# A change to a kernel

A Trainium2 kernel in Tile. Each change is traced through the code before it is run; then its result is given, and at the end why.

## The inputs

From the reference program:

~~~python
D_MODEL = 1024
BATCH = 1
SEQ = 512
DEPTH = 2
ATTN_WIDTH = D_MODEL // 2
RNN_WIDTH = D_MODEL - ATTN_WIDTH
DIFF_HEAD_DIM = 64
N_DIFF_HEADS = ATTN_WIDTH // (2 * DIFF_HEAD_DIM)
V_HEAD_DIM = 2 * DIFF_HEAD_DIM
ROT_DIM = DIFF_HEAD_DIM // 4
ROPE_THETA = 500000.0
LRU_BLOCK = 64
N_LRU_BLOCKS = RNN_WIDTH // LRU_BLOCK
CONV_WIDTH = 4
LRU_C = 8.0
D_FF = 4 * D_MODEL
PLE_DIM = 256
Q_BLOCK = 128
EPS = 1e-6
IN_WIDTH = 3 * ATTN_WIDTH + 2 * RNN_WIDTH
GRID_W = 64
CTX_LEN = 256
N_MIXERS = 3
F32 = jnp.float32
M_EXPAND = 2
M_DI = M_EXPAND * D_MODEL
M_HEADDIM = 64
M_NH = M_DI // M_HEADDIM
M_NG = 8
M_HPG = M_NH // M_NG
M_NS = 128
M_CONV_W = 5
M_CHUNK = 128
M_CONV_CH = M_DI + 2 * M_NG * M_NS
M_IN = M_DI + M_CONV_CH + 2 * M_NH
A_HEADDIM = 64
A_NH = D_MODEL // A_HEADDIM
A_NKV = 4
A_REP = A_NH // A_NKV
A_W = A_NH * A_HEADDIM
A_KW = A_NKV * A_HEADDIM
A_IN = 2 * A_W + 2 * A_KW
A_QBLOCK = 128
ROPE_BASE = 10000.0
S_DI = D_MODEL
S_GROUP = 16
S_NG = S_DI // S_GROUP
def setup_inputs(seed=0):
    out = dict(first_inputs(seed))
    for name, value in second_inputs(seed + 1).items():
        if name != "x":
            out[name + "_2"] = value
    return out
def setup_inputs(seed=0):
    import zlib
    import numpy as np
    out = dict(_drawn_inputs(seed))
    spreads = {}
    factors = {'lam_q': 4.287,
     'b_gate_a': 8.0,
     'b_gate_x': 8.0,
     'g_ple': 7.429,
     'ctx_2': 4.517,
     'norm_w_2': 6.307,
     'final_norm_w_2': 23.142,
     'm_conv_b_2': 7.127,
     'm_d_2': 200.0,
     'm_norm_w_2': 8.0,
     'a_q_norm_2': 8.0,
     'a_k_norm_2': 8.0}
    for name, (base, spread) in spreads.items():
        noise = np.random.default_rng([zlib.crc32(name.encode()), seed]).standard_normal(out[name].shape)
        drawn = base * np.exp(spread * noise) if base else spread * noise
        out[name] = jnp.asarray(drawn.astype(out[name].dtype))
    for name, factor in factors.items():
        out[name] = (out[name] * factor).astype(out[name].dtype)
    return out
~~~

## The kernel

This version passes the check below. Parts that the changes do not touch are left out, as marked.

~~~python
import math
from contextlib import ExitStack
from collections import deque
from itertools import chain, cycle, islice
import numpy as np
import concourse.bacc as bacc
import concourse.bass as bass
import concourse.tile as tile
from concourse import mybir
F32 = mybir.dt.float32
# ... lines 11 to 16 stand in the diff
PSUM = bass.MemoryType.PSUM
DRAM = bass.MemoryType.DRAM
S = 512
D = 1024
KT = D // 128
EPS = 1e-6
NEG = -1e30
TWO_PI_A = 6.28125
TWO_PI_B = 1.93500518798828125e-3
TWO_PI_C = 2 * math.pi - TWO_PI_A - TWO_PI_B
ROUND = 12582912.0
class Weights:
# ... lines 29 to 33 left out
    def _load(self):
        i = self.nload
        kk, mm, srcs = self.specs[i]
        raw = self.pool.tile([128, kk, mm], F32, name="wraw", tag="wraw", bufs=3)
        for m0, src in srcs:
            self.nc.sync.dma_start(raw[:, :, m0:m0 + src.shape[2]], src)
        self.raw[i] = raw
        self.nload += 1
    def _split(self):
        i = self.nsplit
        kk, mm, _ = self.specs[i]
        raw = self.raw.pop(i)
        hi = self.pool.tile([128, kk, mm], F32R, name="whi", tag="whi", bufs=2)
        lo = self.pool.tile([128, kk, mm], F32R, name="wlo", tag="wlo", bufs=2)
        self.nc.scalar.activation(hi, raw, AF.Copy)
        self.nc.gpsimd.tensor_sub(lo, raw, hi)
        self.parts[i] = (hi, lo)
# ... lines 51 to 63 left out
def run(steps):
    for _ in steps:
        pass
def weave(main, side, per):
    due = 0.0
    for _ in main:
# ... lines 70 to 73 left out
def block(w, k0, kk, m0, mm):
    return w[k0 * 128:(k0 + kk) * 128, m0:m0 + mm].rearrange("(k p) m -> p k m", p=128)
class Net:
    def __init__(self, tc, t, ctx):
        self.tc, self.nc, self.t = tc, tc.nc, t
        nc = self.nc
        self.cst = ctx.enter_context(tc.tile_pool(name="cst", bufs=1))
        self.wp = ctx.enter_context(tc.tile_pool(name="wp", bufs=1))
        self.xp = ctx.enter_context(tc.tile_pool(name="xp", bufs=1))
        self.sm = ctx.enter_context(tc.tile_pool(name="sm", bufs=2))
# ... lines 84 to 88 left out
    def bank(self, use):
        i = next(self.uses[use])
        pool, n = (self.psa if 3 < i < 8 else self.psb), 512 if i < 8 else 1024
        return pool.tile([128, n], F32, name="bank%d" % i, tag="bank%d" % i)
# ... lines 93 to 101 left out
    def mmb(self):
        return self.bank("mm")
    def aux(self):
        return self.bank("aux")
    def consts(self):
        nc, t = self.nc, self.t
        idx = self.xp.tile([128, 128], I32, name="idx", tag="sq", bufs=2)
        nc.gpsimd.iota(idx, pattern=[[1, 128]], base=0, channel_multiplier=-1)
        self.ident = self.cst.tile([128, 128], F32, name="ident")
        nc.vector.tensor_scalar(self.ident, idx, 0.0, None, op0=OP.is_equal)
        self.ident_b = self.cst.tile([128, 128], BF16, name="ident_b")
        nc.vector.tensor_copy(self.ident_b, self.ident)
        self.mask = self.cst.tile([128, 128], BF16, name="mask")
        nc.vector.tensor_scalar(self.mask, idx, 0.0, NEG, op0=OP.is_gt, op1=OP.mult)
# ... lines 116 to 119 left out
    def col(self, name, j=0):
        o = self.t["col_at"][name] + j
        return self.cols[:, o:o + 1]
    def rsqrt(self, ss, n, scale):
        v = self.sm.tile([128, n], F32, name="rs_v", tag="rs_v%d" % n)
        self.nc.vector.tensor_scalar(v, ss, scale, EPS, op0=OP.mult, op1=OP.add)
        return self.newton(v, n)
    def newton(self, v, n, pool=None):
        nc = self.nc
        sh = self.sm.tile([128, n], I32, name="rs_s", tag="rs_s%d" % n)
        nc.vector.tensor_scalar(sh, v.bitcast(I32), 1, None, op0=OP.logical_shift_right)
        y = (pool or self.sm).tile([128, n], F32, name="rs_y", tag="rs_y%d" % n)
        nc.vector.tensor_scalar(y.bitcast(I32), sh, -1.0, float(0x5F3759DF), op0=OP.mult, op1=OP.add)
        a = self.sm.tile([128, n], F32, name="rs_a", tag="rs_a%d" % n)
        for i in range(3):
            nc.vector.scalar_tensor_tensor(a, y, -0.5, y, op0=OP.mult, op1=OP.mult)
            nc.vector.tensor_mul(a, a, v)
            nc.vector.scalar_tensor_tensor(y, a, 1.5, y, op0=OP.add, op1=OP.mult)
        return y
    def sums(self, *accs):
        self.accs = [(pool.tile([128, S], F32, name="acc", tag=tag, bufs=1), gain) for pool, tag, gain in accs]
    def square(self, k, h):
        nc = self.nc
        for acc, gain in self.accs:
            sq = self.xp.tile([128, S], F32, name="sq", tag="sq", bufs=2) if k else acc
            self.square_by = nc.scalar.activation(sq, h, AF.Square, scale=self.col(gain, k) if gain else 1.0)
            if k:
                nc.vector.tensor_add(acc, sq, acc)
    def norm(self, h, gain):
        nc = self.nc
        hi, lo = [], []
        for k in range(KT):
            g = self.col(gain, k)
            xh = self.xp.tile([128, S], F32R, name="xh", tag="xh%d" % k)
            xl = self.xp.tile([128, S], F32R, name="xl", tag="xl%d" % k)
            nc.scalar.activation(xh, h[k], AF.Copy, scale=g)
            nc.vector.scalar_tensor_tensor(xl, h[k], g, xh, op0=OP.mult, op1=OP.subtract)
            hi.append(xh)
            lo.append(xl)
        return hi, lo
    def colsums(self, *accs):
        pc, i = self.aux(), 0
        for acc in accs:
# ... lines 163 to 166 left out
    def stats(self, acc, scale, pool=None):
# ... lines 168 to 170 left out
    def spread(self, rc, n, pool=None):
        nc = self.nc
        pb = self.aux()
        dg = self.xp.tile([128, 4, 128], F32, name="dg", tag="sq", bufs=2)
# ... lines 175 to 180 left out
    def mm3(self, out, lh, ll, rh, rl, start, stop):
        mm = self.nc.tensor.matmul
        mm(out, lh, rh, start=start, stop=False)
        mm(out, lh, rl, start=False, stop=False)
        mm(out, ll, rh, start=False, stop=stop)
    def channels(self, hi, lo, kks, evac, nm=2):
# ... lines 187 to 210 left out
    def tokens(self, blocks, evac):
        ps = [self.mmb() for _ in blocks]
        nb = len(blocks)
        for c in range(4):
# ... lines 215 to 217 left out
            for n, (j, i) in enumerate(order):
                hi, lo, b = blocks[i]
# ... lines 220 to 290 left out
        nc.vector.reduce_sum(dots, lq, axis=AX)
# ... lines 292 to 310 left out
    def softplus(self, x, n, sign, pool):
        nc = self.nc
        mk = lambda nm: pool.tile([x.shape[0], n], F32, name="sp_" + nm, tag="sp_%s%d" % (nm, n))
        e, s, s2, p = mk("e"), mk("s"), mk("s2"), mk("p")
# ... lines 315 to 401 left out
        for _ in steps:
# ... lines 403 to 410 left out
        for _, j in order:
            next(parts[j][0], None)
            yield
    def rope_out(self, mp, b, p, rc, parts):
        nc = self.nc
        if b % 2:
            tok = self.xp.tile([128, 8, 64], F32, name="tok", tag="sq", bufs=2)
        else:
            tok = mp.tile([128, 8, 64], F32, name="tok", tag="tok", bufs=2)
# ... lines 420 to 422 left out
        cs = self.cos[:, b, None, :].to_broadcast([128, 8, 8])
# ... lines 424 to 430 left out
        def turn():
            pt = self.aux().rearrange("p (h q) -> p h q", h=4)
# ... lines 433 to 439 left out
    def heads(self, l, mp, qk, v):
# ... lines 441 to 443 left out
        for i in range(len(units) + 3):
# ... lines 445 to 449 left out
            if 0 < i <= len(units):
                hd, b = units[i - 1]
                pe, w = done[hd, b], (b + 1) * 128
                pt = self.aux()
# ... lines 454 to 456 left out
                x = self.ap.tile([128, S], F32, name="pt", tag=("ah%d" if hd % 2 else "al%d") % (4 + b))
# ... lines 458 to 462 left out
            if i > 2 and i % 4 == 2:
                pt = self.aux()
# ... lines 465 to 468 left out
    def scores(self, l, mp, qk, b, sums):
# ... lines 470 to 473 left out
        for c in range(2):
# ... lines 475 to 477 left out
            mm = nc.tensor.matmul
# ... lines 479 to 491 left out
    def values(self, l, mp, hd, pts, v, sums):
        nc = self.nc
        po = self.aux().rearrange("p (b e) -> p b e", b=4)
        es = slice(hd * 128, (hd + 1) * 128)
        for b in range(4):
            for kb in range(b + 1):
                nc.tensor.matmul(po[:, b], pts[b][:, kb * 128:(kb + 1) * 128], v[:, kb, es], start=kb == 0, stop=kb == b)
        r0 = self.sm.tile([128, 4], F32, name="r0")
        nc.vector.reciprocal(r0, sums[:, 0])
        ss = self.sm.tile([128, 4], F32, name="ss")
        sq = mp.tile([128, 128], F32, name="osq", tag="osq", bufs=2)
        for b in range(4):
            nc.scalar.activation(sq, po[:, b], AF.Square, scale=r0[:, b:b + 1], accum_out=ss[:, b:b + 1])
        r = self.rsqrt(ss, 4, 1.0 / 128)
        nc.vector.tensor_mul(r, r, r0)
        on = mp.tile([128, 4, 128], F32, name="on")
        for b in range(4):
            nc.vector.scalar_tensor_tensor(on[:, b], po[:, b], r[:, b:b + 1], self.gsub[:, l],
                                           op0=OP.mult, op1=OP.mult)
        return on
    def split2(self, k, src, eng=None):
# ... lines 513 to 521 left out
    def recur(self, l, mp, xr, hs, gh, gl):
        nc = self.nc
        mk = lambda nm, dt=F32, bufs=1: mp.tile([128, S], dt, name="l" + nm, tag="l" + nm, bufs=bufs)
# ... lines 525 to 543 left out
            a = self.xp.tile([128, S], F32, name="la", tag="acc", bufs=1) if j % 2 else mk("a")
# ... lines 545 to 577 left out
    def mlp(self, l, h):
        nc = self.nc
        xh, xl = self.norm(h, "g_mlp%d" % l)
        _, rb = self.stats(self.accs[0][0], 1.0 / D)
        ctx = ExitStack()
        mp = ctx.enter_context(self.tc.tile_pool(name="mlp%d" % l, bufs=1))
# ... lines 584 to 610 left out
    def ple(self, l, h):
        nc, t = self.nc, self.t
        ctx = ExitStack()
        mp = ctx.enter_context(self.tc.tile_pool(name="ple%d" % l, bufs=1))
# ... lines 615 to 621 left out
        _, rb = self.stats(self.accs[0][0], 1.0 / D)
# ... lines 623 to 644 left out
    def first(self):
# ... lines 646 to 648 left out
        self.banks(mm=(4, 5, 6, 7), sc=(0, 1), aux=(2, 3))
# ... lines 650 to 652 left out
        for k in range(KT):
# ... lines 654 to 657 left out
            h.append(x)
        self.sums((self.xp, "acc", None))
# ... lines 660 to 666 left out
    def mods(self, l, mp):
        nc, t = self.nc, self.t
        c = mp.tile([128, 2, D], F32, name="mc")
        nc.scalar.dma_start(c, t["cond"].partition_broadcast(128))
        th = mp.tile([128, 2, D], F32, name="mth")
        nc.scalar.activation(th, c, AF.Tanh, scale=0.5)
        nc.vector.scalar_tensor_tensor(th, th, 1.0, c, op0=OP.add, op1=OP.mult)
        raw = self.cst.tile([128, 2, 24], F32, name="mraw", tag="mraw")
        mod = self.cst.tile([128, 2, 24], F32, name="mod%d" % l)
        for j in range(24):
            w = mp.tile([128, D], F32, name="mw", tag="mw", bufs=2)
            nc.scalar.dma_start(w, t["mod_wT"][l, j * 128:(j + 1) * 128])
            for v in range(2):
                junk = mp.tile([128, D], F32, name="mj", tag="mj", bufs=1)
                nc.vector.scalar_tensor_tensor(junk, w, 0.5, th[:, v], op0=OP.mult, op1=OP.mult,
                                               accum_out=raw[:, v, j:j + 1])
            if j == 23:
# ... lines 684 to 688 left out
                for v in range(2):
                    nc.vector.scalar_tensor_tensor(gs[:, v], mod[:, v, 8:16], 1.0, self.cols[:, o:o + 8],
                                                   op0=OP.add, op1=OP.mult)
# ... lines 692 to 696 left out
            yield
    def modulate(self, h, n, r, l, v, xh, xl, tmp, tag):
        nc = self.nc
        for k in range(KT):
# ... lines 701 to 703 left out
            nc.scalar.activation(xh[k], u, AF.Identity, bias=sh)
            nc.vector.scalar_tensor_tensor(xl[k], u, sh, xh[k], op0=OP.add, op1=OP.subtract)
    def context(self, l):
        nc, t = self.nc, self.t
        if l == 0:
            self.pool("xc", side="right")
            p = self.pool("ct", side="right")
# ... lines 711 to 715 left out
        acc = p.tile([128, 256], F32, name="acc", tag="acc")
        for k in range(KT):
            sq = p.tile([128, 256], F32, name="sq", tag="sq", bufs=2) if k else acc
            nc.scalar.activation(sq, hc[k], AF.Square)
            if k:
                nc.vector.tensor_add(acc, sq, acc)
        rc, rb = self.stats(acc, 1.0 / D, p)
# ... lines 723 to 725 left out
        if l == 0:
            self.close("ct")
    def latent0(self):
        nc = self.nc
        h = self.h
        acc, ac2 = self.accs[0][0], self.accs[1][0]
        pc = self.colsums(acc, ac2)
        v = self.sm.tile([128, 8], F32, name="v2")
        nc.vector.tensor_scalar(v[:, :4], pc[:, :4], 1.0 / D, EPS, op0=OP.mult, op1=OP.add)
        nc.vector.tensor_scalar(v[:, 4:], v[:, :4], EPS, None, op0=OP.mult)
        nc.vector.scalar_tensor_tensor(v[:, 4:], pc[:, 4:8], 1.0 / D, v[:, 4:], op0=OP.mult, op1=OP.add)
        r = self.r_first = self.newton(v, 8, self.cst)
        rb2 = self.spread(r[:, 4:], 4)
        xh = [self.xp.tile([128, S], F32R, name="xh", tag="xh%d" % k) for k in range(KT)]
        xl = [self.xp.tile([128, S], F32R, name="xl", tag="xl%d" % k) for k in range(KT)]
        self.modulate(h, S, rb2, 0, 0, xh, xl, self.xp, "sq")
        self.xlat = xh, xl
    def second_specs(self):
        t, sp = self.t, []
        w = t["m_in_w"]
        tile_ = lambda w, k0, m0: sp.append((8, 128, [(0, block(w, k0, 8, m0, 128))]))
        dt = block(w, 0, 8, 6144, 64)
        sp.append((8, 128, [(0, dt), (64, dt)]))
# ... lines 749 to 754 left out
        for ms in ((0, 1, 2), (3, 4, 5), (6, 7)):
            for half in range(2):
                for m in ms:
                    tile_(t["m_out_w"], 8 * half, 128 * m)
        w = t["a_in_w"]
        tok = lambda m0: [sp.append((2, 512, [(0, block(w, k0, 2, m0, 512))])) for k0 in (0, 2, 4, 6)]
        gate8 = lambda m0: [tile_(w, 0, 1536 + m) for m in (m0, m0 + 128)]
        gate = lambda m0: [sp.append((4, 256, [(0, block(w, k0, 4, 1536 + m0, 256))])) for k0 in (0, 4)]
        out = lambda k0, kk, mm: [sp.append((kk, mm, [(0, block(t["a_out_w"], k0, kk, m0, mm))])) for m0 in range(0, D, mm)]
        tok(1024), tok(1024), tok(0), tok(512), gate(0), gate(256), gate8(512), gate8(768)
        out(0, 4, 256), out(4, 2, 512), out(6, 1, 1024), out(7, 1, 1024)
        return sp
    def both(self, k0, ev_c, ev_l, parts, ops, last=True):
# ... lines 768 to 770 left out
        if k0 == 0:
            parts[:] = [self.mmb()]
        for k in range(8):
            self.mm3(parts[0][:, :256], wh[:, k], wl[:, k], ch[k], cl[k], k0 + k == 0, last and k == 7)
        if last:
            ev_c(parts[0][:, :256])
        yield
        if k0 == 0:
            parts.append(self.mmb())
        for k in range(8):
            self.mm3(parts[1], wh[:, k], wl[:, k], xh[k], xl[k], k0 + k == 0, last and k == 7)
            if k == 3:
                yield
        if last:
            ev_l(parts[1])
        yield
    def mamba(self):
        nc, t = self.nc, self.t
        self.close("ap", "res")
        self.banks(mm=(4, 5, 6), py=(7,), sc=(0, 1), aux=(2, 3))
        mp = self.pool("mp")
        xh, xl = self.xlat
        ops = (xh, xl, self.xch, self.xcl)
# ... lines 794 to 805 stand in the diff
            u = self.padded(mp)
            o = mp.tile([128, 770], F32, name=tag, tag=tag, bufs=bufs)
            out.append(o)
            def ev_c(p):
                nc.scalar.activation(u[:, 2:258], p, AF.Copy)
            def ev_l(p):
                nc.scalar.activation(u[:, 260:772], p, AF.Copy)
# ... lines 813 to 819 stand in the diff
                def f(p):
                    nc.scalar.activation(th[:, c], p, AF.Tanh, scale=0.5)
                    nc.vector.scalar_tensor_tensor(z[:, c], th[:, c], 1.0, p, op0=OP.add, op1=OP.mult)
                return f
            yield from self.both(0, ev(slice(0, 256)), ev(slice(256, 768)), [], ops)
        x = mp.tile([128, 768], F32, name="dx", tag="xs", bufs=4)
        ev = lambda c: lambda p: nc.scalar.activation(x[:, c], p, AF.Identity, bias=self.col("m_dt_bias"))
        run(self.both(0, ev(slice(0, 256)), ev(slice(256, 768)), [], ops))
        self.steps(mp, x)
        ssd, sz = iter(()), []
        for g in range(8):
            xs, bc = [], []
            slot = [conv(2 * g, "xs", 4, xs), conv(2 * g + 1, "xs", 4, xs), conv(16 + g, "bt", 1, bc), conv(24 + g, "ct", 2, bc)]
            if g:
                slot = [gate(sz), gate(sz)] + slot
            weave(chain(*slot), ssd, self.SSD_STEPS / 18)
            run(ssd)
            sz = []
            ssd = self.ssd(mp, g, bc, xs, sz)
        weave(chain(gate(sz), gate(sz)), ssd, self.SSD_STEPS / 6)
# ... lines 840 to 842 left out
        nc = self.nc
        u = mp.tile([128, 774], F32, name="cu", tag="cu", bufs=2)
        nc.gpsimd.memset(u[:, 0:2], 0.0)
        nc.gpsimd.memset(u[:, 258:260], 0.0)
        nc.gpsimd.memset(u[:, 772:774], 0.0)
        return u
    def conv(self, mp, tile_, u, o):
        nc = self.nc
        a = mp.tile([128, 770], F32, name="ca", tag="ca", bufs=2)
        w = lambda i: self.hcw[:, 32 * i + tile_:32 * i + tile_ + 1]
# ... lines 853 to 859 stand in the diff
        nc, t = self.nc, self.t
        tp = mp
        slots = {"e": ("xs", 4), "p": ("xs", 4), "l": ("xs", 4), "keep": ("z", 2), "a": ("z", 2), "pk": ("zt", 1)}
        mk = lambda nm: mp.tile([128, 768], F32, name="d" + nm, tag=slots[nm][0], bufs=slots[nm][1])
        e, p = mk("e"), mk("p")
        nc.vector.scalar_tensor_tensor(e, x, -1.0, x, op0=OP.mult, op1=OP.min)
        nc.scalar.activation(e, e, AF.Exp)
        q = _log1p_poly()
        nc.vector.tensor_scalar(p, e, q[-1], None, op0=OP.mult)
        for c in q[-2::-1]:
            nc.vector.scalar_tensor_tensor(p, p, c, e, op0=OP.add, op1=OP.mult)
        nc.vector.scalar_tensor_tensor(p, x, 0.0, p, op0=OP.max, op1=OP.add)
        dt = p
        a = tp.tile([128, 1], F32, name="da")
        nc.scalar.activation(a, self.col("m_a_log"), AF.Exp)
        nc.vector.tensor_scalar(a, a, -1.0, None, op0=OP.mult)
        keep = mk("keep").rearrange("p (c s) -> p c s", c=6)
        nc.gpsimd.memset(keep, 1.0)
        nc.gpsimd.memset(keep[:, :, 0:1], 0.0)
        da, la = mk("a"), mk("l")
        nc.vector.tensor_scalar(da, dt, a, None, op0=OP.mult)
        nc.vector.tensor_tensor_scan(la, keep.rearrange("p c s -> p (c s)"), da, 0.0, op0=OP.mult, op1=OP.add)
        tot = tp.tile([128, 6], F32, name="tot")
        c3 = lambda v: v.rearrange("p (c s) -> p c s", c=6)
        nc.vector.tensor_copy(tot, c3(la)[:, :, 127])
        tb = tot[:, :, None].to_broadcast([128, 6, 128])
        for r in (slice(32, 64), slice(96, 128)):
            nc.vector.tensor_sub(da[r], da[r], la[r])
            nc.vector.tensor_add(c3(la)[r], c3(da)[r], tb[r])
        ld = e
        nc.vector.tensor_scalar(ld, dt, 1e-37, None, op0=OP.max)
        nc.scalar.activation(ld, ld, AF.Ln)
# ... lines 892 to 903 stand in the diff
        nc.scalar.activation(pk[lo], da[lo], AF.Exp)
        self.tok = mp.tile([128, 6, 128], F32, name="tokf")
        for c0, n in ((0, 4), (4, 2)):
            pt = self.aux()
# ... lines 908 to 915 stand in the diff
        nc.tensor.matmul(pd[:, :384], self.ones[:64], dg.rearrange("p a b -> p (a b)"), start=True, stop=True)
        self.cdec = mp.tile([128, 6, 64], F32, name="cdec")
        nc.scalar.activation(self.cdec.rearrange("p a b -> p (a b)"), pd[:, :384], AF.Copy)
    def ssd(self, mp, g, bc, xs, sz):
        nc = self.nc
        mm = nc.tensor.matmul
# ... lines 922 to 928 stand in the diff
        xtok = mp.tile([128, 6, 256], F32, name="xtok", tag="xtok")
# ... lines 930 to 935 stand in the diff
                prev[d][b] = a
        wts, yos, pys = {}, {}, {}
        def T_x(c0):
            pt = self.aux()
            for c in range(2):
                for j in range(2):
                    nc.tensor.transpose(pt[:, (2 * c + j) * 128:(2 * c + j + 1) * 128], xs[j][:, tk(c0 + c)], self.ident)
            nc.scalar.activation(flat(xtok[:, c0:c0 + 2]), pt, AF.Copy)
        def T_b(c0, n):
            pt = self.aux()
            for c in range(n):
                nc.tensor.transpose(pt[:, c * 128:(c + 1) * 128], bt[:, tk(c0 + c)], self.ident)
            nc.scalar.activation(flat(btok[:, c0:c0 + n]), pt[:, :n * 128], AF.Copy)
        def CB(c0, n):
            p = self.aux()
# ... lines 951 to 965 stand in the diff
                    tmp = mp.tile([128, 256], F32, name="car", tag="car", bufs=1)
# ... lines 967 to 989 stand in the diff
            p = self.aux().rearrange("p (d e) -> p d e", d=2)
            ds = [d for d in range(2) if c in prev[d]]
            for d in ds:
                mm(p[:, d], ct[:, tk(c)], st[:, prev[d][c], d], start=True, stop=True)
            yo = yos[c] = mp.tile([128, 2, 256], F32, name="yo", tag="yo", bufs=2)
            for d in ds:
# ... lines 996 to 1001 stand in the diff
                pys[c0] = self.bank("py").rearrange("p (j s) -> p j s", j=2)
            py, cc = pys[c0], slice((c - c0) * 128, (c - c0) * 128 + 128)
            d0 = 0 if c in prev[0] else 1
            for j in range(2):
                for r in range(2):
                    i = 2 * j + r
                    mm(py[r * 64:(r + 1) * 64, j, cc], xtok[:, c, i * 64:(i + 1) * 64], wts[c][:, i], start=True, stop=False)
                mm(py[:, j, cc], yos[c][:, d0, j * 128:(j + 1) * 128], self.ident, start=False, stop=True)
            if c == c0:
# ... lines 1011 to 1065 stand in the diff
        Y(5)
    def mamba_out(self):
        nc, t = self.nc, self.t
        def operands(half, lat, ctx, tg):
            ops = [[pl.tile([128, n], F32R, name="yx", tag=tag % k) for k in range(KT)]
                   for pl, n, tag in ((lat, S, tg + "h%d"), (lat, S, tg + "l%d"), (ctx, 256, "xch%d"), (ctx, 256, "xcl%d"))]
            for k in range(KT):
                y = self.yst.tile([128, 768], F32, name="oy", tag="oy", bufs=2)
                nc.scalar.dma_start(y, self.y_dram[8 * half + k])
                g = self.col("m_norm_w", 8 * half + k)
                for hi, lo, v in ((ops[0][k], ops[1][k], y[:, 256:]), (ops[2][k], ops[3][k], y[:, :256])):
                    nc.scalar.activation(hi, v, AF.Copy, scale=g)
                    nc.vector.scalar_tensor_tensor(lo, v, g, hi, op0=OP.mult, op1=OP.subtract)
            return ops
        first = operands(0, self.xp, self.xc, "x")
        self.close("mp")
        self.banks(mm=(4, 5, 6, 7, 0, 1), aux=(2, 3))
# ... lines 1083 to 1087 left out
        self.sums((self.xp, "acc", None))
        parts = [[] for _ in range(8)]
# ... lines 1090 to 1098 left out
        for k in range(KT):
            nc.vector.scalar_tensor_tensor(h[k], h[k], self.col("g_final", k), rb, op0=OP.mult, op1=OP.mult)
# ... lines 1101 to 1103 left out
        def add(m, v, r, hh, n):
            def f(p):
                u = op.tile([128, S], F32, name="ou", tag="ou", bufs=2)
                nc.vector.tensor_mul(u[:, :n], p, r)
                nc.vector.scalar_tensor_tensor(hh[m], u[:, :n], self.mod[0][:, v, 16 + m:17 + m], hh[m],
                                               op0=OP.mult, op1=OP.add)
# ... lines 1110 to 1112 left out
        for ms in groups:
# ... lines 1114 to 1116 left out
            todo = [self.both(8, add(m, 1, rbc, hc, 256), add(m, 0, rb, h, S), parts[m], second) for m in ms]
# ... lines 1118 to 1124 left out
    def latent1(self):
        h = self.h
        _, rb = self.stats(self.accs[0][0], 1.0 / D)
        xh = [self.xp.tile([128, S], F32R, name="xh", tag="xh%d" % k) for k in range(KT)]
        xl = [self.xp.tile([128, S], F32R, name="xl", tag="xl%d" % k) for k in range(KT)]
        self.modulate(h, S, rb, 1, 0, xh, xl, self.xp, "sq")
        self.xlat = xh, xl
    def attention(self):
        nc, t = self.nc, self.t
        xh, xl = self.xlat
        ap = self.pool("at")
# ... lines 1136 to 1139 left out
        nc.scalar.dma_start(gn, t["qk_norm"].partition_broadcast(128))
        tabs = []
        for i in range(2):
            tb = wk.tile([128, 4, 2, 64], F32, name="tab%d" % i)
            nc.vector.tensor_mul(tb[:, :, 0], tab[:, :, 0], gn[:, i:i + 1, :].to_broadcast([128, 4, 64]))
# ... lines 1145 to 1151 left out
            tabs.append(tb)
# ... lines 1153 to 1156 left out
        def normed(src, nh, b, tb):
            sq = wk.tile([128, 8, 64], F32, name="hsq", tag="hsq", bufs=2)
            x = wk.tile([128, 8, 64], F32, name="hx", tag="hx", bufs=3)
            f = lambda v: v[:, :nh].rearrange("p h d -> p (h d)")
            nc.scalar.activation(f(x), src, AF.Copy)
            nc.scalar.activation(f(sq), src, AF.Square)
            ss = self.sm.tile([128, nh], F32, name="hss", tag="hss%d" % nh)
            nc.vector.reduce_sum(ss, sq[:, :nh], axis=AX)
            r = self.rsqrt(ss, nh, 1.0 / 64)
            o = wk.tile([128, 8, 64], F32, name="ho", tag="ho", bufs=4)
            if tb is None:
                nc.gpsimd.tensor_mul(o[:, :nh], x[:, :nh], gn[:, 1:2, :].to_broadcast([128, nh, 64]))
            else:
                nc.gpsimd.tensor_mul(o[:, :nh], x[:, :nh], tb[:, b, 0:1].to_broadcast([128, nh, 64]))
                sv = tb[:, b, 1].rearrange("p (a f d) -> p a f d", a=2, f=2)
                for a in range(2):
                    for e in range(2):
                        q = lambda v, e: v[:, :nh].rearrange("p h (a f d) -> p h a f d", a=2, f=2)[:, :, a, e]
                        nc.vector.tensor_mul(q(sq, e), q(x, 1 - e),
                                             sv[:, a, e][:, None, :].to_broadcast([128, nh, 16]))
                nc.vector.tensor_add(o[:, :nh], o[:, :nh], sq[:, :nh])
            nc.vector.tensor_mul(o[:, :nh], o[:, :nh], r[:, :, None].to_broadcast([128, nh, 64]))
            return o
        def doubled(o, h0, n):
            d = wk.tile([128, 4, 2, 64], F32, name="hd", tag="hd", bufs=2)
            nc.scalar.activation(d[:, :n], o[:, h0:h0 + n, None, :].to_broadcast([128, n, 2, 64]), AF.Copy)
            pt = self.aux()
            for i in range(n):
                nc.tensor.transpose(pt[:, i * 128:(i + 1) * 128], d[:, i].rearrange("p a d -> p (a d)"), self.ident)
            return pt
        def kv(b, p):
            nc.scalar.activation(vt[:, b], p[:, 256:], AF.Copy)
            o = normed(p[:, :256], 4, b - 2, None if b < 2 else tabs[1])
            def turn():
                src = doubled(o, 0, 4).rearrange("p (h q) -> p h q", h=4)
                s = slice(b * 128, (b + 1) * 128)
                nc.scalar.activation(kh[:, :, s], src, AF.Copy)
                nc.vector.tensor_sub(kl[:, :, s], src, kh[:, :, s])
            self.todo.append(turn)
        def queries(half):
            def ev(b, p):
                o = normed(p, 8, b, tabs[0])
                def turn(i):
                    q, s = qt[2 * half + i], slice(b * 128, (b + 1) * 128)
                    src = doubled(o, 4 * i, 4).rearrange("p (h q) -> p h q", h=4)
                    nc.scalar.activation(q[:, :, s], src, AF.Copy)
                    nc.vector.tensor_sub(q[64:, :, s], src[64:], q[64:, :, s])
# ... lines 1204 to 1206 left out
        def gate_pair(nm):
            def ev(m, p):
                g = ag.tile([128, S], F32, name="ag", tag="ag", bufs=4)
                th = ag.tile([128, S], F32, name="gth", tag="gth", bufs=1)
                nc.scalar.activation(th, p, AF.Tanh, scale=0.5)
# ... lines 1212 to 1220 left out
        self.banks(mm=(0, 1, 2, 3), aux=(6, 7))
# ... lines 1222 to 1236 left out
        self.banks(mm=(4, 5), aux=(6, 7))
# ... lines 1238 to 1242 left out
        self.banks(mm=(4,), sc=(8, 9), aux=(5, 6), py=(7,))
# ... lines 1244 to 1252 left out
        def last_part():
            ps, w = [], {k: self.w.next() for k in (6, 7)}
            def mm(k, i):
                s = slice(i * 128, (i + 1) * 128)
                self.mm3(ps[i], w[k][0][:, 0, s], w[k][1][:, 0, s], *o2[k], k == 6, k == 7)
            for i in range(8):
                ps.append(self.mmb())
                if i < 5:
                    mm(6, i)
            for i in range(8):
                if i > 4:
                    mm(6, i)
                mm(7, i)
                gate, h = self.mod[1][:, 0, 16 + i:17 + i], self.h[i]
                if i in (1, 3, 5):
                    u = wk.tile([128, S], F32, name="ou", tag="ptt", bufs=4)
                    nc.scalar.activation(u, ps[i], AF.Copy, scale=gate)
                    nc.gpsimd.tensor_add(h, u, h)
                else:
                    nc.vector.scalar_tensor_tensor(h, ps[i], gate, h, op0=OP.mult, op1=OP.add)
                self.square(i, h)
        def scores(hd, b):
            kv_ = hd // 4
            sc = self.bank("sc")
            qs = qt[kv_][:, hd % 4, b * 128:(b + 1) * 128]
            for c in (slice(0, 512), slice(512, 768)):
                nc.tensor.matmul(sc[:, c], qs, kh[:, kv_, c], start=True, stop=False)
                nc.tensor.matmul(sc[:, c], qs, kl[:, kv_, c], start=False, stop=True)
            mx = self.sm.tile([128, 1], F32, name="mx1")
            nc.vector.reduce_max(mx, sc[:, :768], axis=AX)
            nc.vector.tensor_scalar(mx, mx, -0.125, None, op0=OP.mult)
            su = self.sm.tile([128, 1], F32, name="su1")
            pe = wk.tile([128, 768], F32, name="pe2", tag="pe2", bufs=3)
            nc.scalar.activation(pe, sc[:, :768], AF.Exp, bias=mx, scale=0.125, accum_out=su)
# ... lines 1287 to 1289 left out
        def turned(pe):
            pt = wk.tile([128, 6, 128], F32, name="ptt", tag="ptt", bufs=4)
            for c0, n in ((0, 4), (4, 2)):
                pp = self.aux()
                for c in range(n):
                    nc.tensor.transpose(pp[:, c * 128:(c + 1) * 128], pe[:, (c0 + c) * 128:(c0 + c + 1) * 128], self.ident)
                dst = pt[:, c0:c0 + n].rearrange("p c q -> p (c q)")
                if n == 4:
                    nc.scalar.activation(dst, pp[:, :n * 128], AF.Copy)
                else:
                    nc.vector.tensor_copy(dst, pp[:, :n * 128])
            return pt
        def attend():
# ... lines 1303 to 1305 left out
            for i in range(len(units) + 2):
# ... lines 1307 to 1311 left out
                if i >= 3 and i % 2:
                    j, b, _ = units[i - 3]
                    if b == 0:
                        po = self.bank("py")
# ... lines 1316 to 1320 left out
                    if b == 3:
# ... lines 1322 to 1324 left out
                        lo = ag.tile([128, S], F32R, name="ol", tag="ol%d" % (j % 4))
                        nc.scalar.activation(hi, u, AF.Copy)
                        nc.vector.tensor_sub(lo, u, hi)
                        o2[j] = (hi, lo)
                yield
# ... lines 1330 to 1341 left out
        self.banks(mm=(4, 0, 1, 2, 3, 5, 6, 7), aux=(5, 6))
        self.sums((self.xp, "acc", None))
        last_part()
        self.close("wk", "at", "ag")
    def finish(self):
        nc, t = self.nc, self.t
        _, rb = self.stats(self.accs[0][0], 1.0 / D)
        with self.tc.issue_after(self.square_by.ins):
            for k in range(KT):
                nc.scalar.activation(self.h[k], self.h[k], AF.Copy, scale=self.col("final_norm", k))
# ... lines 1352 to 1354 left out
def _log1p_poly():
    x = 0.5 + 0.5 * np.cos(np.pi * (np.arange(200) + 0.5) / 200)
    c = np.polynomial.chebyshev.Chebyshev.fit(x, np.log1p(x) / x, 11, domain=[0, 1])
    p = c.convert(kind=np.polynomial.Polynomial, domain=[-1, 1]).coef
# ... lines 1359 to 1372 left out
def columns(parts):
    at, cols, n = {}, [], 0
    for name, v in parts:
        c = np.ascontiguousarray(v.reshape(-1, 128).T)
        at[name] = n
        cols.append(c)
        n += c.shape[1]
    return at, np.ascontiguousarray(np.concatenate(cols, axis=1))
def axial_tables():
    f = np.float32
    pos = np.arange(S)
    inv = f(10000.0) ** (-np.arange(0, 32, 2, dtype=f) / f(32))
    tab = np.zeros((S, 2, 2, 2, 16), f)
    for a, p in enumerate((pos // 64, pos % 64)):
        ang = p.astype(f)[:, None] * inv
        tab[:, 0, a] = np.cos(ang)[:, None]
        tab[:, 1, a, 0], tab[:, 1, a, 1] = -np.sin(ang), np.sin(ang)
    return tab.reshape(4, 128, 2, 64).transpose(1, 0, 2, 3)
def layout(inputs):
    g = {k: np.asarray(v) for k, v in inputs.items()}
    parts = []
    for l in range(2):
        parts += [("g_mix%d" % l, g["g_mix"][l]), ("g_mlp%d" % l, g["g_mlp"][l]), ("g_ple%d" % l, g["g_ple"][l]),
                  ("conv_w%d" % l, g["conv_w"][l]), ("conv_b%d" % l, g["conv_b"][l])]
    for n in ("b_gate_a", "b_gate_x", "lru_lambda"):
        for l in range(2):
            parts.append((n + str(l), g[n][l]))
    parts.append(("g_final", g["g_final"]))
    for l in range(2):
# ... lines 1402 to 1408 stand in the diff
    for i, n in enumerate(("w_gate_a", "w_gate_x")):
        for b in range(8):
            s = slice((b % 2) * 64, (b % 2) * 64 + 64)
            gates[:, i, b // 2, s, s] = g[n][:, b]
    a = {
        "xT": g["x"][0].T, "pT": g["p"][:, 0].transpose(0, 2, 1), "positions": g["positions"].reshape(4, 128).T,
        "cols": cols, "w_gate": gates.reshape(2, 8, 128, 128),
        "lam_q": g["lam_q"].reshape(4, 64), "lam_k": g["lam_k"].reshape(4, 64), "g_subln": g["g_subln"],
# ... lines 1417 to 1422 stand in the diff
    a["qk_norm"] = np.stack([g["a_q_norm_2"][0], g["a_k_norm_2"][0]])
    a["axial"] = axial_tables()
    for n in ("w_in", "w_out", "w_mlp_in", "w_mlp_out", "w_ple_gate", "w_ple_proj"):
        a[n] = g[n]
    return at, {k: np.ascontiguousarray(v) for k, v in a.items()}
def kernel(**inputs):
    from concourse.bass_utils import run_bass_kernel_spmd as run
    at, arrays = layout(inputs)
    nc = bacc.Bacc("TRN2", target_bir_lowering=False, num_devices=1)
    t = {k: nc.dram_tensor(k, v.shape, mybir.dt.from_np(v.dtype), kind="ExternalInput").ap() for k, v in arrays.items()}
    t["col_at"] = at
# ... lines 1434 to 1437 left out
    return np.ascontiguousarray(r.results[0]["out"].T).reshape(1, S, D)
~~~

## The check

Each version is built for the chip and then run in the instruction-level simulator with its race detector on. The run must end, and the outputs must be finite and agree with the reference within bounds. A version can fail by a data race, a semaphore race, a deadlock, NaN or inf, wrong values, a read of memory that it has not written, or a refusal by the build. The simulator fills memory that was never written with NaN and refuses most reads of bytes that still belong to an earlier tile. Tile gives a tile its slot at its first write; tiles of one tag take their slots in the order in which the code first writes them, while other ready work may be reordered; a deadlock over slots is found when the kernel is built.

## Change 1, to the kernel above

~~~diff
--- before.py
+++ after.py
@@ -11,6 +11,7 @@
 F32R = mybir.dt.float32r
 BF16 = mybir.dt.bfloat16
 I32 = mybir.dt.int32
+U8 = mybir.dt.uint8
 AF = mybir.ActivationFunctionType
 OP = mybir.AluOpType
 AX = mybir.AxisListType.X
@@ -794,12 +795,22 @@
         o = t["col_at"]["m_conv_w"]
         self.hcw = mp.tile([128, 192], F32, name="hcw")
         nc.vector.tensor_scalar(self.hcw, self.cols[:, o:o + 192], 0.5, None, op0=OP.mult)
-        self.sel = mp.tile([128, 64], F32R, name="sel")
-        nc.vector.tensor_add(self.sel, self.ident[:, :64], self.ident[:, 64:])
-        self.mask2 = mp.tile([128, 128], BF16, name="mask2")
+        sel = mp.tile([128, 16], F32, name="sel")
+        half = mp.tile([128, 16], F32, name="half")
+        for out, k0 in ((sel, 0), (half, 64)):
+            nc.vector.reduce_sum(out, self.ident[:, k0:k0 + 64].rearrange("p (g r) -> p g r", r=4), axis=AX)
+        self.sel = mp.tile([128, 16], F32R, name="self")
+        nc.vector.tensor_add(self.sel, sel, half)
+        self.selq = mp.tile([128, 64], F32R, name="selq")
+        nc.vector.tensor_add(self.selq, self.ident[:, :64], self.ident[:, 64:])
+        self.rth = mp.tile([128, 4], F32, name="rth")
+        nc.vector.reduce_sum(self.rth, self.ident.rearrange("p (g r) -> p r g", r=4), axis=AX)
+        self.before = mp.tile([128, 128], U8, name="before")
         idx = self.xp.tile([128, 128], I32, name="idx2", tag="sq", bufs=2)
         nc.gpsimd.iota(idx, pattern=[[1, 128]], base=0, channel_multiplier=-1)
-        nc.vector.tensor_scalar(self.mask2, idx, 0.0, NEG, op0=OP.is_lt, op1=OP.mult)
+        nc.vector.tensor_scalar(self.before, idx, 0.0, None, op0=OP.is_lt)
+        self.skip = mp.tile([128, 32], F32, name="skip")
+        nc.scalar.dma_start(self.skip, t["m_d"].partition_broadcast(128))
         self.y_dram = self.dr.tile([16, 128, 768], F32, name="y_dram")
         self.yacc = self.yst.tile([128, 768], F32, name="yacc")
         def conv(tile_, tag, bufs, out):
@@ -813,7 +824,7 @@
                 self.conv(mp, tile_, u, o)
             yield from self.both(0, ev_c, ev_l, [], ops)
         def gate(out):
-            th = mp.tile([128, 768], F32, name="zt", tag="zt")
+            th = mp.tile([128, 770], F32, name="zt", tag="zt")[:, :768]
             z = mp.tile([128, 768], F32, name="z", tag="z", bufs=2)
             out.append(z)
             def ev(c):
@@ -853,7 +864,7 @@
         nc.scalar.activation(a, u[:, 2:772], AF.Identity, scale=w(2), bias=w(5))
         for i in (0, 1, 3, 4):
             nc.vector.scalar_tensor_tensor(a, u[:, i:i + 770], w(i), a, op0=OP.mult, op1=OP.add)
-        th = mp.tile([128, 770], F32, name="cth", tag="cth", bufs=1)
+        th = mp.tile([128, 770], F32, name="cth", tag="zt", bufs=1)
         nc.scalar.activation(th, a, AF.Tanh)
         nc.vector.scalar_tensor_tensor(o, th, 1.0, a, op0=OP.add, op1=OP.mult)
     def steps(self, mp, x):
@@ -892,12 +903,15 @@
         nq = x
         nc.vector.tensor_sub(nq, ld, la)
         lo = slice(64, 128)
-        self.rows = []
-        for nm, v in (("R", la), ("Q", nq)):
-            o = mp.tile([128, 768], F32R, name="row" + nm)
+        self.rowQ = mp.tile([128, 768], F32R, name="rowQ")
+        rows = mp.tile([128, 768], F32R, name="rows", tag="bt")
+        for o, v in ((rows, la), (self.rowQ, nq)):
             nc.scalar.activation(o, v, AF.Copy)
             nc.vector.tensor_sub(o[lo], v[lo], o[lo])
-            self.rows.append(o)
+        self.sums4 = mp.tile([128, 6, 4, 128], F32R, name="sums4")
+        for c in range(6):
+            nc.vector.tensor_mul(self.sums4[:, c], rows[:, None, c * 128:(c + 1) * 128].to_broadcast([128, 4, 128]),
+                                 self.rth[:, :, None].to_broadcast([128, 4, 128]))
         pk = mk("pk")
         nc.scalar.activation(pk[:64], la[:64], AF.Exp)
         nc.vector.tensor_add(c3(da)[lo], c3(nq)[lo], tb[lo])
@@ -908,8 +922,13 @@
             for c in range(n):
                 nc.tensor.transpose(pt[:, c * 128:(c + 1) * 128], pk[:, (c0 + c) * 128:(c0 + c + 1) * 128], self.ident)
             nc.scalar.activation(self.tok[:, c0:c0 + n].rearrange("p c s -> p (c s)"), pt[:, :n * 128], AF.Copy)
+        self.dtok = mp.tile([128, 6, 32], F32, name="dtok")
+        pt = self.aux()[:, :384].rearrange("p (c h) -> p c h", c=6)
+        for c in range(6):
+            nc.tensor.transpose(pt[:, c], dt[:64, c * 128:(c + 1) * 128], self.ident[:64, :64])
+        nc.scalar.activation(self.dtok, pt[:, :, 32:], AF.Copy)
         nc.scalar.activation(tot, tot, AF.Exp)
-        dg = tp.tile([64, 6, 64], F32, name="dgc")
+        dg = self.xp.tile([64, 6, 64], F32, name="dgc", tag="sq", bufs=2)
         nc.vector.tensor_mul(dg, self.ident[:64, None, :64].to_broadcast([64, 6, 64]),
                              tot[:64, :, None].to_broadcast([64, 6, 64]))
         pd = self.aux()
@@ -922,7 +941,6 @@
         bt, ct = bc
         at = [0, 128, 258, 386, 514, 642]
         tk = lambda c: slice(at[c], at[c] + 128)
-        rowR, rowQ = self.rows
         r4 = lambda v: v.rearrange("p (r d) -> p r d", r=4)
         flat = lambda v: v.rearrange("p c s -> p (c s)")
         btok = mp.tile([128, 6, 128], F32, name="btok", tag="btok")
@@ -930,6 +948,7 @@
         cb = mp.tile([128, 6, 128], F32, name="cb", tag="cb")
         st = mp.tile([128, 6, 2, 256], F32, name="st", tag="st")
         factor = lambda c, o, d: self.tok[:, c, o + 32 * d + 4 * g:o + 32 * d + 4 * g + 4][:, :, None].to_broadcast([128, 4, 64])
+        direct = mp.tile([128, 6, 4], F32, name="direct")
         prev = [{}, {}]
         for d, order in ((0, (0, 1, 2, 3, 4, 5)), (1, (1, 0, 5, 4, 3, 2))):
             for a, b in zip(order, order[1:]):
@@ -951,15 +970,26 @@
             for c in range(n):
                 mm(p[:, c * 128:(c + 1) * 128], bt[:, tk(c0 + c)], ct[:, tk(c0 + c)], start=True, stop=True)
             nc.scalar.activation(flat(cb[:, c0:c0 + n]), p[:, :n * 128], AF.Copy)
+            cs = slice(c0, c0 + n)
+            dd = self.sm.tile([128, 6], F32, name="dd")
+            for c in range(c0, c0 + n):
+                junk = self.xp.tile([128, 128], F32, name="dj", tag="sq", bufs=2)
+                nc.vector.scalar_tensor_tensor(junk, cb[:, c], 1.0, self.ident, op0=OP.mult, op1=OP.mult,
+                                               accum_out=dd[:, c:c + 1])
+            nc.vector.tensor_mul(direct[:, cs], self.dtok[:, cs, 4 * g:4 * g + 4],
+                                 dd[:, cs, None].to_broadcast([128, n, 4]))
+            nc.vector.tensor_add(direct[:, cs], direct[:, cs],
+                                 self.skip[:, None, 4 * g:4 * g + 4].to_broadcast([128, n, 4]))
         def S(c):
+            ds = [d for d in range(2) if c in prev[d].values()]
             xw = mp.tile([128, 2, 256], F32, name="xw", tag="xw", bufs=2)
-            for d in range(2):
+            for d in ds:
                 nc.gpsimd.tensor_mul(r4(xw[:, d]), r4(xtok[:, c]), factor(c, 64, d))
-            return lambda: S_mm(c, xw)
-        def S_mm(c, xw):
+            return lambda: S_mm(c, xw[:, ds[0]:ds[-1] + 1], st[:, c, ds[0]:ds[-1] + 1], 256 * len(ds))
+        def S_mm(c, xw, to, n):
             p = self.aux()
-            mm(p, btok[:, c], flat(xw), start=True, stop=True)
-            nc.scalar.activation(flat(st[:, c]), p, AF.Copy)
+            mm(p[:, :n], btok[:, c], flat(xw), start=True, stop=True)
+            nc.scalar.activation(flat(to), p[:, :n], AF.Copy)
         def carry():
             for d, order in ((1, (1, 0, 5, 4, 3)), (0, (0, 1, 2, 3, 4))):
                 for a, b in zip(order, order[1:]):
@@ -967,23 +997,17 @@
                     f = self.cdec[:, b, 32 * d + 4 * g:32 * d + 4 * g + 4]
                     nc.vector.tensor_mul(r4(tmp), r4(st[:, a, d]), f[:, :, None].to_broadcast([128, 4, 64]))
                     nc.vector.tensor_add(st[:, b, d], st[:, b, d], tmp)
-        def E(c, d):
+        def E(c):
             ck = slice(c * 128, (c + 1) * 128)
-            pe = self.bank("sc")
-            h0 = 32 * d + 4 * g
-            mm(pe, rowQ[:, ck], self.sel[:, h0:h0 + 4, None].to_broadcast([128, 4, 128]), start=True, stop=False)
-            for r in range(4):
-                mm(pe[:, r * 128:(r + 1) * 128], self.sel[:, h0 + r:h0 + r + 1].to_broadcast([128, 128]),
-                   rowR[:, ck], start=False, stop=False)
-            m = self.mask2 if d == 0 else self.mask
-            mm(pe, self.ident_b, m[:, None, :].to_broadcast([128, 4, 128]), start=False, stop=True)
-            if d == 0:
-                wts[c] = mp.tile([128, 4, 128], F32, name="wt", tag="wt", bufs=4)
-                nc.scalar.activation(flat(wts[c]), pe, AF.Exp)
-            else:
-                e = mp.tile([128, 512], F32, name="ee", tag="ee", bufs=1)
-                nc.scalar.activation(e, pe, AF.Exp)
-                nc.vector.tensor_add(flat(wts[c]), flat(wts[c]), e)
+            pe = [self.bank("sc").rearrange("p (r s) -> p r s", r=4) for _ in range(2)]
+            for d in (1, 0):
+                i = 8 * d + g
+                mm(pe[d], self.rowQ[:, ck], self.selq[:, 4 * i:4 * i + 4, None].to_broadcast([128, 4, 128]),
+                   start=True, stop=False)
+                mm(pe[d], self.sel[:, i:i + 1].to_broadcast([128, 128]), self.sums4[:, c], start=False, stop=True)
+            nc.vector.copy_predicated(pe[0], self.before[:, None, :].to_broadcast([128, 4, 128]), pe[1])
+            wts[c] = mp.tile([128, 4, 128], F32, name="wt", tag="wt", bufs=4)
+            nc.scalar.activation(wts[c], pe[0], AF.Exp)
         def W(c):
             nc.vector.tensor_mul(wts[c], wts[c], cb[:, c, None, :].to_broadcast([128, 4, 128]))
         def O(c):
@@ -996,6 +1020,9 @@
                 nc.vector.tensor_mul(r4(yo[:, d]), r4(p[:, d]), factor(c, 0, d))
             if len(ds) == 2:
                 nc.gpsimd.tensor_add(yo[:, 0], yo[:, 0], yo[:, 1])
+            own = self.xp.tile([128, 256], F32, name="own", tag="acc", bufs=1)
+            nc.gpsimd.tensor_mul(r4(own), r4(xtok[:, c]), direct[:, c, :, None].to_broadcast([128, 4, 64]))
+            nc.gpsimd.tensor_add(yo[:, ds[0]], yo[:, ds[0]], own)
         def Y(c):
             c0 = c - c % 2
             if c == c0:
@@ -1011,55 +1038,53 @@
                 return
             for j in range(2):
                 y = mp.tile([128, 256], F32, name="y", tag="y", bufs=2)
-                nc.vector.scalar_tensor_tensor(y, xs[j][:, at[c0]:at[c0] + 256], self.col("m_d", 2 * g + j), py[:, j],
-                                               op0=OP.mult, op1=OP.add)
                 tt = slice(c0 * 128, c0 * 128 + 256)
-                nc.vector.scalar_tensor_tensor(y, y, 0.5, sz[j][:, tt], op0=OP.mult, op1=OP.mult)
+                nc.vector.scalar_tensor_tensor(y, py[:, j], 0.5, sz[j][:, tt], op0=OP.mult, op1=OP.mult)
                 nc.scalar.dma_start(self.y_dram[2 * g + j, :, tt], y)
                 if g == 0 and j == 0:
                     nc.scalar.activation(self.yacc[:, tt], y, AF.Square)
                 else:
-                    sq = mp.tile([128, 256], F32, name="ysq", tag="ysq", bufs=2)
+                    sq = self.xp.tile([128, 256], F32, name="ysq", tag="sq", bufs=2)
                     nc.scalar.activation(sq, y, AF.Square)
                     nc.gpsimd.tensor_add(self.yacc[:, tt], sq, self.yacc[:, tt])
-        E(0, 0), E(0, 1)
+        E(0)
         yield
         T_x(0), T_x(2)
         yield
         T_x(4), T_b(0, 4)
         s0, s1 = S(0), S(1)
         yield
-        T_b(4, 2), E(1, 0)
-        yield
-        s0(), E(1, 1)
+        T_b(4, 2), E(1)
+        yield
+        s0()
         s5 = S(5)
         yield
         s1(), CB(0, 4)
         s4 = S(4)
         yield
-        s5(), E(2, 0), W(0)
+        s5(), E(2), W(0)
         s3 = S(3)
         yield
-        s4(), E(2, 1), W(1)
+        s4(), W(1)
         s2 = S(2)
         yield
         s3(), CB(4, 2), W(2)
         yield
-        s2(), E(3, 0)
-        yield
-        E(3, 1), carry(), W(3)
+        s2(), E(3)
+        yield
+        carry(), W(3)
         yield
         O(0), O(1)
         yield
-        Y(0), O(2), E(4, 0)
-        yield
-        Y(1), E(4, 1), W(4)
+        Y(0), O(2), E(4)
+        yield
+        Y(1), W(4)
         yield
         O(3), Y(2)
         yield
         Y(3), O(4)
         yield
-        E(5, 0), E(5, 1), O(5), W(5)
+        E(5), O(5), W(5)
         yield
         Y(4)
         yield
@@ -1402,7 +1427,7 @@
         parts += [("norm_w%d" % l, g["norm_w_2"][l]), ("mod_b%d" % l, g["mod_b_2"][l])]
     twice = lambda v: np.concatenate([v.reshape(-1), v.reshape(-1)])
     parts += [("final_norm", g["final_norm_w_2"]), ("m_conv_w", g["m_conv_w_2"][0]), ("m_conv_b", g["m_conv_b_2"][0]),
-              ("m_norm_w", g["m_norm_w_2"][0]), ("m_d", np.repeat(g["m_d_2"][0], 64)),
+              ("m_norm_w", g["m_norm_w_2"][0]),
               ("m_dt_bias", twice(g["m_dt_bias_2"][0])), ("m_a_log", twice(g["m_a_log_2"][0]))]
     at, cols = columns(parts)
     gates = np.zeros((2, 2, 4, 128, 128), np.float32)
@@ -1417,6 +1442,7 @@
     }
     for n in ("m_in_w", "m_out_w", "a_in_w", "a_out_w"):
         a[n] = g[n + "_2"][0]
+    a["m_d"] = g["m_d_2"][0]
     a["cT"] = g["ctx_2"][0].T
     a["cond"] = np.stack([g["c_2"][0], g["c_ctx_2"]])
     a["mod_wT"] = g["mod_w_2"].transpose(0, 2, 1)
~~~

### Trace

1. The diff, hunk by hunk.
 - `U8` is added.
 - Setup: `sel`/`half` [128,16], `self.sel` [128,16] F32R, `selq` [128,64] F32R, `rth` [128,4], `before` [128,128] U8 (replaces `mask2`), `skip` [128,32] by DMA.
 - `gate`: `zt` grows to 770 columns, sliced to 768. `cth` moves to tag `zt`.
 - `steps`: `rowQ` is kept, `rows` goes to tag `bt`, `sums4` [128,6,4,128] is new, `dtok` [128,6,32] is new through an aux bank, `dgc` moves to xp tag `sq`.
 - `ssd`: `direct` [128,6,4] is filled in `CB`. `S` is limited to the directions used. `E` becomes one call with both sc banks and a `copy_predicated`. `O` adds `own` (xp `acc`). `Y` drops the skip term, and `ysq` moves to xp `sq`.
 - The schedule calls change. `m_d` leaves `cols` and becomes its own array.

2. Selectors. `sel[p,g]` sums ident columns 4g..4g+3, so it is 1 for p//4 == g with p < 64. `half` gives the same for p-64. Their sum selects hi row group i and lo row group 64+4i. `rth[p,r]` sums ident columns congruent to r mod 4, so it is 1 when p%4 == r. Each reduction runs over the last axis, with shapes [128,16,4] to [128,16] and [128,4,32] to [128,4].

3. Does the new `E` matmul give the old rows? With i = 8d+g, `sums4[p,c,r,s] = rows[p,c*128+s]*(p%4==r)`. Summing over p with `sel[:, i]` leaves p = 4i+r and 64+4i+r, the hi and lo parts of la for head 32d+4g+r. For d=1, g=7: i=15, rows 60..63 and 124..127. `selq[:, 4*i:4*i+4]` is the old `h0` slice. Output is [128,4,128], 512 fp32, one bank. The `start=True` matmul covers the whole bank before the accumulating one, which fits the flag rule in the Trainium skill's "PSUM — Partial Sum Buffer".

4. Mask direction. idx = free - partition, so `before` is 1 where s < t. Old d=0 was killed for idx < 0 and old d=1 for idx > 0. The new `pe[0]` keeps d=0 for s >= t and takes d=1 for s < t. Only the diagonal d=1 term is missing. Unselected exponents may be large, but they are overwritten before `AF.Exp`, so no inf arises there.

5. Is the missing diagonal restored? The d=1 diagonal exponent is la-la+ld, whose exp is dt of rows 32..63. `dtok` transposes `dt[:64]` into pt [128,6,64] (384 columns) and copies `pt[:, :, 32:]`. `dd[:, c]` is the row sum of cb times ident, thus cb[t,t]. `direct` is dt_back*cb[t,t] + m_d per head 4g..4g+3, and `own` multiplies xtok by it. The old skip used `xs` with m_d repeated 64 times, the same values through the transpose `T_x`. The clamp at 1e-37 makes no visible difference.

6. Is `dt` intact at `dtok`? `dt = p` sits in one of four `xs` slots with x, e and l. `ld` overwrites e and `nq` overwrites x. Nothing writes p after the max/add line, and the first `xs` conv comes after `steps`. Its values are current.

7. Operand rules of `copy_predicated`. The output is PSUM fp32; the mask is SBUF U8; the data `pe[1]` is the one PSUM tensor input. The skill's PSUM page allows one PSUM tensor input for VectorE and requires 4-byte writes, both met. Only one SBUF input exists, so no quadrant pair arises. Whether the old destination counts as a second input is something the Trainium skill does not say; its text counts tensor inputs, and here those are mask and data.

8. Banks. `sc=(0,1)`: each `E` takes bank 0 for `pe[0]` and bank 1 for `pe[1]`. The d=1 matmuls go first, then d=0, then the copy, then Exp. The next `E` writes bank 1 after the copy and bank 0 after Exp. Accesses to both are tracked by Tile, including the write by DVE over the PE write. No cycle forms.

9. `S(c)` restricted. `prev[0].values()` is 0..4; `prev[1].values()` is 1,0,5,4,3. c=0: both; c=2: [0], 256 columns; c=5: [1], slice 1:2. `carry` for d=1 touches 1,0,5,4,3, for d=0 it touches 0..4. `O` reads `st[:, prev[d][c], d]`, always in these sets. No unwritten state or unwritten half of `xw` is read. `xw` has two slots: S(0),S(1), then s0() before S(5), s1() before S(4), s5() before S(3), s4() before S(2).

10. `O`/`Y`. c=0: ds=[1]; c=1: ds=[0]; otherwise both, combined into yo[:,0]. `own` is added to `ds[0]`, which equals `d0` in `Y`. Every c has a non-empty ds, so no chunk loses its skip.

11. Order of calls. CB(0,4) comes before W(0) and O(0); CB(4,2) before W(4), O(4), O(5). E(c) precedes W(c) for each c, W(5) after E(5) in one line. `wt` has 4 slots: E(0..3), then E(4) after Y(0), E(5) after Y(1). Neither waits on something coded later. For CB(4,2), `dd` columns 4:6 are written and only those are read.

12. Shared tags. `zt`: pk is last read by the transposes in `steps`; after that gates and convs run one after another in the chain, each finishing with its tile before the next starts, and `ssd` uses none. `bt`: `rows` is last read by the six `sums4` products, before the first `bt` conv. xp `sq`: idx2, dgc, dj, ysq are all short; idx2, dgc and ysq are produced and consumed at once, and the junk output dj is never read. xp `acc`: the accumulators are read by `colsums` in `latent0`; `mamba_out` calls `self.sums` anew, with `r_first` kept in `cst`. Each old holder is therefore done. The default `bufs` of `self.pool` is in lines left out.

13. Space per partition in mp. Gone: sel 256, mask2 256, cth 3080, rowR 3072, dgc 1536, ee 2048, ysq 2048 = 12296. New: sel, half, self 192, selq 256, rth 16, before 128, skip 128, zt +8, sums4 12288, dtok 768, direct 96 = 13880. That is +1584 bytes, less 64 for `cols`, plus padding and the small `dd`. The total cannot be formed from the printed lines, so this remains a modest risk of refusal.

14. Inputs. `m_d` is [32], broadcast to [128,32]. `col_at` recomputes offsets, and the only printed read of `col("m_d")` is removed. The `hcw` slice still starts at its own name.

15. Weighing. No fault was found: the algebra closes in steps 3 to 5, and the subset of states in step 9. The riskiest new access is `copy_predicated(pe[0], ..., pe[1])` with two PSUM operands, closed by the one-PSUM-input count in step 7; then the roughly 1.5 KiB of growth. The forecast is a pass.

Verdict before the run: it passes the check (chance of passing: 80 in 100).

### Result

The version passed the check.

## Why change 1 passed

A near version produced NaN or inf:

~~~text
NonfiniteError: dt.float32@bank0_10960_set:[[512, 128], [1, 128]]_acted has 7384 nonfinite elements, 45.068359375%
~~~

From that version to this one (the hunks that bear on the fault; 10 others are left out):

~~~diff
--- before.py
+++ after.py
@@ -994,17 +998,15 @@
                     nc.vector.tensor_mul(r4(tmp), r4(st[:, a, d]), f[:, :, None].to_broadcast([128, 4, 64]))
                     nc.vector.tensor_add(st[:, b, d], st[:, b, d], tmp)
-        def E(c, d):
-            pe = self.bank("sc")
-            i = 8 * d + g
-            mm(pe, self.sel[:, i:i + 1].to_broadcast([128, 128]), flat(self.sums4[:, c]), start=True, stop=True)
-            if d == 0:
-                e = wts[c] = mp.tile([128, 4, 128], F32, name="wt", tag="wt", bufs=4)
-            else:
-                e = self.xp.tile([128, 4, 128], F32, name="ee", tag="acc", bufs=1)
-            for r in range(4):
-                h = 32 * d + 4 * g + r
-                nc.scalar.activation(e[:, r], pe[:, r * 128:(r + 1) * 128], AF.Exp, bias=self.tokq[:, c, h:h + 1])
-            if d == 1:
-                nc.vector.copy_predicated(wts[c], self.before[:, None, :].to_broadcast([128, 4, 128]), e)
+        def E(c):
+            ck = slice(c * 128, (c + 1) * 128)
+            pe = [self.bank("sc").rearrange("p (r s) -> p r s", r=4) for _ in range(2)]
+            for d in (1, 0):
+                i = 8 * d + g
+                mm(pe[d], self.rowQ[:, ck], self.selq[:, 4 * i:4 * i + 4, None].to_broadcast([128, 4, 128]),
+                   start=True, stop=False)
+                mm(pe[d], self.sel[:, i:i + 1].to_broadcast([128, 128]), self.sums4[:, c], start=False, stop=True)
+            nc.vector.copy_predicated(pe[0], self.before[:, None, :].to_broadcast([128, 4, 128]), pe[1])
+            wts[c] = mp.tile([128, 4, 128], F32, name="wt", tag="wt", bufs=4)
+            nc.scalar.activation(wts[c], pe[0], AF.Exp)
         def W(c):
             nc.vector.tensor_mul(wts[c], wts[c], cb[:, c, None, :].to_broadcast([128, 4, 128]))
~~~

The change could most easily have broken at the exponent. With the additive masks gone, `pe[0]` holds forward exponents on both sides of the diagonal, and those at free index < partition can be large and positive. The new `E` runs `nc.vector.copy_predicated(pe[0], ..., pe[1])` first and `nc.scalar.activation(wts[c], pe[0], AF.Exp)` second, so no wrong-side value reaches Exp. The diagonal term lost from d=1 returns through `direct` and `own`.

The near version ran Exp over whole 128-column slices, `pe[:, r * 128:(r + 1) * 128]`, and selected afterwards. The message fits: `[[512, 128], [1, 128]]` is one such slice of a 512-wide bank, and 7384 of 16384 elements is 45.068359375%. The strict triangle has 8128 elements, so all but a band near the diagonal could overflow. `bank0` makes d=0 likely, since `E(c, 0)` takes the first bank of `sc=(0, 1)`.

The deciding rule comes from the message: an activation result that is not finite fails, even where `copy_predicated` would replace or skip it. By the code those infinities would not survive selection on a chip (not run). The kernel before the change added `NEG` to the wrong side before Exp.

The trace in hindsight. Step 4 decided it: the unselected exponents "are overwritten before `AF.Exp`", exactly what separates the two versions. Steps 3 and 5 close the algebra. Recounted: 12296 bytes gone, 13880 new, a difference of 1584; 64 for the 16 `m_d` columns; carried states 0..4 and 1, 0, 5, 4, 3. 

Step 12 leaned on the unprinted pool default, and step 13 could not form the total; the pass settles that the kernel builds and fits. It also shows that checker and build accept the `copy_predicated` of step 7 with data and output in PSUM. How the chip treats its old destination stays open.

To carry over. When an additive mask before Exp is replaced by a predicated copy, check that the selection comes before Exp: this checker rejects infinities in the activation's result even where a later select would discard them.
